# A change to a kernel

A Trainium2 kernel in raw Bass for eight cores. Each change is traced through the code before it is run; then its result is given, and at the end why.

## The inputs

From the reference program:

~~~python
D_MODEL = 1024
BATCH = 8
SEQ = 4096
DEPTH = 1
DEC_BATCH = 32
DEC_SEQ = 32
PAST_LEN = 2048
CHUNK = 64
N_PAST_CHUNKS = 8
N_BAND = N_PAST_CHUNKS + 1
D_CONV = D_MODEL // 2
D_ATT = D_MODEL - D_CONV
HEAD_DIM = 64
N_HEADS = D_ATT // HEAD_DIM
CONV_W = 3
REL_CLIP = 128
N_REL = 2 * REL_CLIP + 1
D_PLE = 256
EPS = 1e-6
SPLITS = (D_CONV, D_CONV, D_CONV, D_CONV, D_ATT, D_ATT, D_ATT, D_ATT)
D_IN = sum(SPLITS)
def setup_inputs(seed: int = 0) -> dict:
    key = jax.random.key(seed)
    ks = jax.random.split(key, 20)
    kv_win = min(N_PAST_CHUNKS * CHUNK, PAST_LEN)
    f32 = jnp.float32
    nrm = lambda k, shape, s: jax.random.normal(k, shape, f32) * s
    return {
        "x_prompt": nrm(ks[0], (BATCH, SEQ, D_MODEL), 1.0),
        "x_sample": nrm(ks[1], (DEC_BATCH, DEC_SEQ, D_MODEL), 1.0),
        "cache_k": nrm(ks[2], (DEPTH, DEC_BATCH, kv_win, N_HEADS, HEAD_DIM), 1.0),
        "cache_v": nrm(ks[3], (DEPTH, DEC_BATCH, kv_win, N_HEADS, HEAD_DIM), 1.0),
        "state_conv": nrm(ks[4], (DEPTH, DEC_BATCH, CONV_W - 1, D_CONV), 1.0),
        "p_prompt": nrm(ks[5], (DEPTH, BATCH, SEQ, D_PLE), 1.0),
        "p_sample": nrm(ks[6], (DEPTH, DEC_BATCH, DEC_SEQ, D_PLE), 1.0),
        "norm_in": 1.0 + nrm(ks[7], (DEPTH, D_MODEL), 0.02),
        "w_in": nrm(ks[8], (DEPTH, D_MODEL, D_IN), D_MODEL ** -0.5),
        "conv_w": nrm(ks[9], (DEPTH, CONV_W, D_CONV), CONV_W ** -0.5),
        "rel_bias": nrm(ks[10], (DEPTH, N_HEADS, N_REL), 0.5),
        "norm_conv": 1.0 + nrm(ks[11], (DEPTH, D_CONV), 0.02),
        "norm_att": 1.0 + nrm(ks[12], (DEPTH, D_ATT), 0.02),
        "w_out": nrm(ks[13], (DEPTH, D_CONV + D_ATT, D_MODEL), (D_CONV + D_ATT) ** -0.5),
        "ple_norm": 1.0 + nrm(ks[14], (DEPTH, D_MODEL), 0.02),
        "w_ple_gate": nrm(ks[15], (DEPTH, D_MODEL, D_MODEL), D_MODEL ** -0.5),
        "w_ple_proj": nrm(ks[16], (DEPTH, D_PLE, D_MODEL), D_PLE ** -0.5),
        "final_norm": 1.0 + nrm(ks[17], (D_MODEL,), 0.02),
    }
~~~

## The kernel

This version passes the check below. Parts that the changes do not touch are left out, as marked.

~~~python
import numpy as np
from contextlib import ExitStack
import concourse.bass as bass
import concourse.mybir as mybir
from concourse.bass_utils import run_bass_kernel_spmd
F32 = mybir.dt.float32
BF16 = mybir.dt.bfloat16
AF = mybir.ActivationFunctionType
ALU = mybir.AluOpType
D = 1024
NT = 33
SAMPLE = 32
EPS = 1e-6
N_CORES = 8
MASK = -1.0e30
RING = 6
XS = 6
XT = 4
GROUP = 4
NW = 82
CHUNK_OF = [i // 4 if i < 64 else 16 + (i - 64) // 2 for i in range(NW)]
NCHUNK = 25
CAST_BY = [("DVE", "ACT", "DVE", "POOL")[i % 4] if i < 64 else ("ACT", "DVE", "POOL", "DVE")[i % 4] for i in range(NW)]
PLACE = [0, 1, 2, 3, 4, 5] * 2 + [0, 1, 2, 3, 4, 5, 2, 3, 4, 5, 4, 5, 4]
KINDS = ("q", "k", "v", "h", "c", "a", "b", "z")
COL = {"h": 0, "b": 512, "c": 1024, "z": 1536, "q": 2048, "k": 2560, "v": 3072, "a": 3584}
W_IN = {k: 8 * i + 8 for i, k in enumerate(KINDS)}
W_OUT, W_P, W_G = 72, 74, 82
class Engine:
    def __init__(self, e):
        self.e, self.passed = e, {}
    def wait_ge(self, sem, n):
        if n > 0 and self.passed.get(sem.name, 0) < n:
            self.passed[sem.name] = n
            self.e.wait_ge(sem, n)
PERIOD = 26.0
FIRST = {"q": (13.0, 2.6), "k": (21.5, 1.8), "v": (31.0, 1.8), "a": (36.5, 12.0), "h": (46.0, 10.5), "c": (50.0, 10.5), "b": (54.0, 10.5), "z": (58.0, 10.5), "S": (28.5, 14.4), "st": (64.5, 10.5), "wo": (78.0, 10.0), "g": (95.0, 14.0)}
THEN = {"q": 0.0, "k": 3.25, "h": 6.5, "c": 9.75, "v": 13.0, "a": 16.25, "b": 19.5, "z": 22.75, "S": 11.3, "st": 32.0, "wo": 53.5, "g": 70.0}
APART = 3.6, 6.5
AFTER_S = 8.7
SECOND, RAMP = 94.0, 30.0
CAST_DUE = 10.0, 3.2
LOADER = "SP"
LAST = {n: {k: 0.0 for k in ("q", "k", "v", "h", "c", "a", "b", "z", "S", "st", "wo", "g")} for n in (29, 30, 31, 32)}
SLACK = {"x": 2.0, "ystore": 2.0, "Tx": 0.5, "fin": 0.5, "sqx": 0.0, "scx": 0.0, "TP": 0.1, "Tm": 0.0}
LATE = {'x': -26, 'sqx': -17, 'rx': -15, 'scx': -12, 'Tx': -9, 'q': 4.0, 'k': 4.0, 'v': 4.0, 'a': 3.0, 'sa': 4.5, 'h': 4.0, 'u': 4.0, 'b': 5.0, 'z': 3.0, 'sz': 4.5, 'sqc': 9.0, 'y': 2.0, 'sqa': 5.0, 'rd': 3.0, 'rr': 6.0, 'ys': 8.0, 'Ty': 9.0, 'sqm': 7.0, 'rm': 9.0, 'scm': 11.0, 'Tm': 13.0, 'sqf': 12.0, 'rf': 14.0, 'fin': 17.0, 'ystore': 19.0, 'm1': 4.0, 't': 3.0, 'gm': 5.0, 'gx': 7.0, 'm': 1.5, 'e': 3.0, 'TP': 4.0, 'hist': 8.0, 'taps': 8.0, 'pT': -12.0}
AHEAD, LAG, EARLY = 6.0, 0.14, 12.0
LENGTH = {"X": 0.7, "P": 1.79, "S": 0.58, "V": 0.31, "st": 0.12, "wo": 1.75, "g": 1.75, "p": 0.45,
          "sqx": 1.26, "scx": 1.16, "q": 0.6, "k": 0.6, "a": 0.61, "h": 0.6, "z": 0.61, "vf": 0.6, "sqc": 0.66, "sqa": 0.83, "e": 1.0, "sqm": 1.26, "scm": 1.16, "t": 0.6, "sqf": 1.26,
          "xT": 1.25, "mask": 0.4, "sm": 0.35, "tab": 3.0, "v": 0.7, "sa": 0.69, "u": 0.7, "taps": 4.0, "b": 0.7, "sz": 1.42, "m": 0.83, "y": 1.62, "rd": 0.16, "ys": 0.66, "m1": 0.76, "gm": 0.69, "fin": 1.3,
          "rx": 0.95, "hist": 0.2, "rr": 1.2, "rm": 0.95, "gx": 1.29, "rf": 0.95, "pT": 0.63, "gf": 2.9, "ck": 0.6, "cv": 0.6,
          "x": 0.46, "Tx": 1.32, "TP": 1.32, "Ty": 1.32, "Tm": 1.32, "ystore": 0.46, "ko": 0.46, "vo": 0.46, "co": 0.46, "rel": 0.46, "gain": 0.46}
FIXED = {"S": 0.4, "V": 0.1, "e": 0.35, "m": 0.15}
SLOW = (50.0, 1.35), (140.0, 1.12)
TRANSFER = {"L": 3.2, "gain": 1.6, "rel": 1.2, "x": 1.6, "Tx": 2.0, "TP": 1.27, "Ty": 1.0, "Tm": 2.0, "ystore": 1.6, "ko": 0.8, "vo": 0.8, "co": 0.3, "pT": 0.3, "ck": 0.9, "cv": 0.9}
BEFORE, AFTER = 0.6, 1.15
ENGINE = {}
for _e, _names in (("PE", "X P S V st wo g p"), ("ACT", "sqx scx q k a h z vf sqc sqa e sqm scm t sqf"), ("DVE", "xT mask sm tab v sa u taps b sz m y rd ys m1 gm fin"),
                   ("POOL", "rx hist rr rm gx rf pT gf ck cv"), ("SP", "x Tx TP Ty Tm ystore ko vo co")):
    for _n in _names.split():
        ENGINE[_n] = _e
READ_BY = {"q": "q", "k": "k", "v": "v", "a": "sa", "h": "h", "c": "u", "b": "b", "z": "sz", "st": "rd", "wo": "m1", "g": "t", "p": "gm"}
def keeps(n):
    return n >= NT - 5
def kv_index(n):
    return n - (NT - 5)
def tenant(c):
    return max((b for b in range(c) if PLACE[b] == PLACE[c]), default=None)
def due_times(n):
    if n < GROUP:
        t = {k: first + more * n for k, (first, more) in FIRST.items()}
        score, apart, stat, wo, g = t["S"], APART[0], t["st"], t["wo"], t["g"]
    else:
        b = SECOND + RAMP * min(n - GROUP, 2) + PERIOD * max(n - GROUP - 2, 0)
        early = LAST.get(n, {})
# ... lines 76 to 85 left out
def tile_work(n):
    d = due_times(n)
    P = {k: d["P", n, k] for k in KINDS}
    S, V3, st, wo, g = [d["S", n, j] for j in range(4)], d["V", n, 3], d["st", n, 0], d["wo", n, 0], d["g", n, 0]
    Tx = ("X", n - 2, 0) if n < GROUP else ("X", n - 2, 0) if n == GROUP else ("Tx", n - 1, 0)
    work = {
        ("x", n, 0): ([("ystore", n - XS, 0)], P["q"] + LATE["x"]), ("sqx", n, 0): ([("x", n, 0), Tx, ("rx", n - 2, 0)], P["q"] + LATE["sqx"]), ("rx", n, 0): ([("sqx", n, 0)], P["q"] + LATE["rx"]),
        ("scx", n, 0): ([("rx", n, 0)], P["q"] + LATE["scx"]),
        ("q", n, 0): ([("P", n, "q"), ("S", n - XT, 3)], P["q"] + LATE["q"]), ("k", n, 0): ([("P", n, "k"), ("S", n - 2, 3) if n >= RING else None, ("vo", n - 1, 0)], P["k"] + LATE["k"]),
        ("v", n, 0): ([("P", n, "v"), ("V", n - 2, 3) if n >= RING else None], P["v"] + LATE["v"]),
        ("a", n, 0): ([("P", n, "a"), EV], P["a"] + LATE["a"]), ("sa", n, 0): ([("a", n, 0), ("y", n - 2, 0)], P["a"] + LATE["sa"]),
# ... lines 97 to 109 left out
    else:
        work["Tx", n, 0] = ([("scx", n, 0), ("P", n - XT, "z")], P["q"] + LATE["Tx"])
    for h in range(2):
        w, e = d["wo", n, h], d["g", n, h]
        work["m1", n, h] = ([("wo", n, h), ("rr", n, 0)], w + LATE["m1"])
        work["t", n, h] = ([("g", n, h), ("gx", n - 1, h), ("sqf", n - 1, 0)], e + LATE["t"])
        work["gm", n, h] = ([("p", n, h), ("t", n, h)], e + LATE["gm"])
        work["gx", n, h] = ([("gm", n, h), ("scm", n, 0)], e + LATE["gx"])
    for h in range(8):
        j, s = h // 2, S[h // 2] + 0.8 * (h % 2)
        work["m", n, h] = ([("S", n, j)], s + LATE["m"])
        work["e", n, h] = ([("m", n, h)] + [("TP", n - (j < 2), (h - 4) % 8 // 2 * 2 + e) for e in range(2)], s + LATE["e"])
        work["TP", n, h] = ([("e", n, h), ("V", n, j - 2) if j > 1 else ("V", n - 1, j + 2)], s + LATE["TP"])
    if keeps(n):
        work["vf", n, 0] = ([("v", n, 0), ("ko", n, 0)], P["v"] + 6)
        work["ko", n, 0] = ([("k", n, 0)], P["k"] + 5)
        work["vo", n, 0] = ([("vf", n, 0)], P["v"] + 7)
    if n >= NT - 2:
        work["co", n, 0] = ([("hist", n, 0)], P["c"] + 12)
    if n == SAMPLE:
        work["sm", 0, 0] = ([("e", SAMPLE - 1, 7)], S[0])
    return work
EV = "ev"
def cast_before(n):
    return [("W", max(i for i in range(n) if CAST_BY[i] == e), 0) for e in ("DVE", "ACT", "POOL")]
def pe_needs(u):
    what, n, j = u
    if what == "X":
        return [("scx", n, 0), ("xT", n - 2, 0)]
    if what == "P":
        out = [("Tx", n, 0), ("xT", n, 0), ("P", n - 1, j), *cast_before(W_IN[j])]
        out += {"q": [("S", n - XT, 3)], "k": [("S", n - 2, 3)], "v": [("V", n - 2, 3)], "a": [("V", n - 2, 3), ("P", n, "c")], "h": [("P", n - 1, "c")], "c": [("P", n, "h"), ("P", n - 3, "z")], "b": [("P", n, "c"), ("P", n - 1, "z")], "z": [("wo", n - 2, 1)]}.get(j, [])
        if j == "z":
            out += [("P", n, k) for k in KINDS if k != "z"]
        return out
    if what == "S":
        return [("e", n, 2 * j - 1) if j else ("e", n - 1, 7), ("q", n, 0), ("k", n, 0), ("tab", 0, 0), ("mask", 0, 0)] + ([("ck", s, j) for s in range(4)] + [("sm", 0, 0)] if n == SAMPLE else [])
    if what == "V":
        return [("TP", n, 2 * j), ("TP", n, 2 * j + 1), ("v", n, 0), ("V", n, j - 1) if j else ("y", n - 1, 0)] + ([("cv", s, j) for s in range(4)] if n == SAMPLE else [])
    if what == "st":
        return [("sqc", n, 0), ("wo", n - 2, 1)]
    if what == "wo":
        return [("Ty", n, 0), ("sz", n, 0), ("wo", n, 0) if j else ("wo", n - 1, 1), *cast_before(W_OUT)]
    if what == "g":
        return [("Tm", n, 0), ("p", n, 0) if j else ("p", n - 1, 1), ("gx", n - 2, 1), *cast_before(W_G)]
    return [("g", n, j), ("pT", n, 0), *cast_before(W_P)]
def make_plan():
    work = {}
    for n in range(NT):
        for u, due in due_times(n).items():
            work[u] = ("PE", LENGTH[u[0]], pe_needs(u), due, due - AHEAD if n >= GROUP else 0.0)
        for u, (follows, due) in tile_work(n).items():
            work[u] = (ENGINE[u[0]], LENGTH[u[0]], follows, due, due - EARLY if u[0] in ("x", "sqx") and n >= GROUP else 0.0)
# ... lines 163 to 169 left out
        work[u] = ("SP", 0.45, [], i - 40.0, 0.0)
# ... lines 171 to 177 left out
        for what, unit in (("ck", "S"), ("cv", "V")):
# ... lines 179 to 184 left out
    free = {"PE": 2.0, "ACT": 2.5, "DVE": 6.6, "POOL": 5.8, "SP": 1.0}
    orders, end, start, turns, uses = {e: [] for e in free}, {}, {}, [], []
    count, followers, ready = {}, {}, {e: [] for e in free}
    for u, (engine, _, follows, *_) in work.items():
        names = {f for f in follows if f is not None and f != EV and f in work}
        count[u] = len(names)
        for f in names:
            followers.setdefault(f, []).append(u)
        if not names:
            ready[engine].append(u)
    rings, coming, left, clock = {"SP": [], "ACT": [], "POOL": []}, [], {}, 0.0
    def length(u):
        t, f = work[u][1], FIXED.get(u[0])
        if f is not None and u[1] < GROUP:
            t = f + (t - f) * (u[1] + 1) / 5
        if u[0] == "TP" or work[u][0] != "PE":
            return t
        return t * next((more for until, more in SLOW if free["PE"] < until), 1.0)
    def landed(u, t):
        end[u] = t
        for f in followers.get(u, ()):
            count[f] -= 1
            if not count[f]:
                ready[work[f][0]].append(f)
    def transfers(until):
# ... lines 210 to 212 left out
        if busy:
            t = min(t, clock + len(busy) * min(left[r[0]] for r in busy))
        if t > until or t == 1e9:
            return False
        for r in busy:
            left[r[0]] -= (t - clock) / len(busy)
        clock = max(clock, t)
        for r in busy:
            if left[r[0]] < 1e-6:
                u = r.pop(0)
                landed(u, t + AFTER + (1.4 if u[0] == "pT" else 0.0))
        while coming and coming[0][0] <= t:
            _, u = coming.pop(0)
            left[u] = TRANSFER[u[0]] * (min(u[1] + 1, 5) / 5 if u[0] == "TP" else 1.0)
            rings[work[u][0]].append(u)
        return True
    def at(u):
        engine, _, follows, _, early = work[u]
        t = max([free[engine], early] + [end[f] + (0.0 if work[f][0] == engine else LAG) + SLACK.get(u[0], 0.0) for f in follows if f in end])
        if u[0] in ("P", "st", "wo", "g", "p") and len(turns) >= 3:
            before = turns[-3]
            reads = [(READ_BY[before[2] if before[0] == "P" else before[0]], before[1], 0 if before[0] in ("P", "st") else before[2])]
            if before[0] == "P" and before[2] == "v" and keeps(before[1]):
                reads.append(("vf", before[1], 0))
            for r in reads:
                if r not in end:
                    return None
                t = max(t, end[r] + LAG)
        if EV in follows and len(uses) >= 2:
            n, k = uses[-2]
            r = ({"a": "sa", "h": "u", "z": "sz"}[k], n, 0)
            if r not in end:
                return None
            t = max(t, end[r] + LAG)
        return t
    while sum(map(len, orders.values())) < len(work):
        best = None
        for engine, units in ready.items():
# ... lines 251 to 258 left out
        t, engine, u = best
# ... lines 260 to 262 left out
        free[engine] = t + length(u)
# ... lines 264 to 275 left out
ORDERS, START, END, TURNS, EV_USES = make_plan()
PE_ORDER, ACT_ORDER, DVE_ORDER, POOL_ORDER, SP_ORDER = (ORDERS[e] for e in ("PE", "ACT", "DVE", "POOL", "SP"))
TURN_NO = {u: i for i, u in enumerate(TURNS)}
EV_NO = {u: i for i, u in enumerate(EV_USES)}
def keys_from(n):
    return 128 * max(0, 4 - n)
def key_pieces(n):
    out = []
    for b in range(keys_from(n) // 128, 5):
        r = ((n - 4 + b) % RING) * 128
        if out and out[-1][0] + out[-1][1] == 128 * b and out[-1][2] + out[-1][1] == r and 128 * b != 512:
            out[-1][1] += 128
        else:
            out.append([128 * b, 128, r])
    return out
CHUNKS = ((0, 0, 576), (64, 64, 640))
def half_of(n):
    return n % 2 if n < GROUP else 0
def build_program():
    nc = bass.Bass("TRN2", target_bir_lowering=False, dynamic_dma_scratch_size=4096)
    di = lambda n, s: nc.dram_tensor(n, s, F32, kind="ExternalInput").ap()
    do = lambda n, s: nc.dram_tensor(n, s, F32, kind="ExternalOutput").ap()
    xa = di("xa", [NT * 128, 1024]); pa = di("pa", [NT, 128, 256])
    ck = di("ck", [4, 128, 2048]); cv = di("cv", [4, 128, 2048])
# ... lines 300 to 304 left out
    with es:
        sbt = lambda n, s, d: es.enter_context(nc.sbuf_tensor(n, s, d))
# ... lines 307 to 310 left out
        T = sbt("T", [128, 4, 2, 192], BF16)
        KT = sbt("KT", [128, 4, RING * 128], BF16)
        V = sbt("V", [128, RING, 512], BF16)
        KC = sbt("KC", [128, 2, 2048], BF16)
        VC = sbt("VC", [128, 2, 2048], BF16)
        QT = sbt("QT", [128, XT, 4, 128], BF16)
# ... lines 317 to 325 left out
        Pe = sbt("Pe", [128, 2, 2, 640], BF16)
        PT = sbt("PT", [128, 2, 2, 5, 128], BF16)
# ... lines 328 to 331 left out
        pT = sbt("pT", [128, 2, 2, 128], BF16)
        gf = sbt("gf", [128, 1024], F32)
        sqc = sbt("sqc", [128, 512], BF16)
# ... lines 335 to 349 left out
        scores_ps = es.enter_context(nc.psum_tensor("scores", [128, 2, 1024], F32))
        pv_ps = es.enter_context(nc.psum_tensor("pv", [128, 512], F32))
        banks = [es.enter_context(nc.psum_tensor(f"bk{i}", [128, 512], F32)) for i in range(3)]
# ... lines 353 to 355 left out
        sem = lambda n: es.enter_context(nc.semaphore(n))
# ... lines 357 to 368 left out
        s_S, s_max, s_exp, s_rc, s_PV, s_pvd, s_y32, s_sqa, s_ys, s_yT = (sem("a_" + n) for n in ("S", "max", "exp", "rc", "PV", "pvd", "y32", "sqa", "ys", "yT"))
        s_PT = [sem(f"a_PT{i}") for i in range(2)]
# ... lines 371 to 378 left out
        PE, ACT, DVE, POOL, SP = (Engine(x) for x in (nc.tensor, nc.scalar, nc.vector, nc.gpsimd, nc.sync))
        T_, S_, V_, G_, Y_ = nc.tensor, nc.scalar, nc.vector, nc.gpsimd, nc.sync
# ... lines 381 to 386 left out
        def place_of(c):
            k = PLACE[c]
            if k < 4:
                return (Wout, Wg)[k // 2][:, 4 * (k % 2):4 * (k % 2) + 4, :].rearrange("p a b -> p (a b)").bitcast(F32)
            return (KC, VC)[k - 4][:].rearrange("p a b -> p (a b)").bitcast(F32)
        def stage(i):
            c = CHUNK_OF[i]
            k, width = i - CHUNK_OF.index(c), 512 if i < 64 else 1024
            return place_of(c)[:, width * k:width * k + width]
        def wait_weights(E, n):
            E.wait_ge(s_wact, CAST_BY[:n].count("ACT"))
            E.wait_ge(s_wdve, CAST_BY[:n].count("DVE"))
            E.wait_ge(s_wpool, CAST_BY[:n].count("POOL"))
        def load(E, c):
            if tenant(c) is not None:
                wait_weights(E, NW - CHUNK_OF[::-1].index(tenant(c)))
            E.e.dma_start(out=place_of(c), in_=wa[128 * c:128 * c + 128, :]).then_inc(s_wst[PLACE[c]], 16)
        def landing(i):
            c = CHUNK_OF[i]
            return s_wst[PLACE[c]], 16 * PLACE[:c + 1].count(PLACE[c])
        def ev_of(n, k):
            return ev[:, EV_NO[n, k] % 2, :]
        def wait_ev(E, n, k):
            i = EV_NO[n, k] - 2
            if i >= 0:
                b, kind = EV_USES[i]
                E.wait_ge({"a": s_a, "h": s_u, "z": s_yc}[kind], b + 1)
        def bank_of(unit):
            return banks[TURN_NO[unit] % 3]
# ... lines 416 to 430 left out
        def x_turn(n):
            return (n - GROUP) // 2 + 1
        def pe_program():
            def transpose_x(n):
                PE.wait_ge(s_scx, n + 1)
                PE.wait_ge(s_g32, 3)
                PE.wait_ge(s_xTd, n - 1)
                for d in range(8):
                    i = T_.matmul(scores_ps[:, n % 2, 128 * d:128 * d + 128], lhsT=xsb[:, n % 2, 128 * d:128 * d + 128], rhs=ident, start=True, stop=True, skip_group_check=True)
                i.then_inc(s_X, 1)
# ... lines 441 to 459 left out
            def scores(n, j):
                PE.wait_ge(s_q, n + 1)
                PE.wait_ge(s_k, n + 1)
                PE.wait_ge(s_exp, 2 * (4 * n + j))
                if n in (0, SAMPLE):
                    PE.wait_ge(s_mask, 2 if n else 1)
# ... lines 466 to 468 left out
                Q = QT[:, n % XT, j, :]
# ... lines 470 to 483 left out
                else:
# ... lines 485 to 492 left out
                    for w in range(2):
                        for p, a, b in ((0, 384, 512), (64, 512, 640), (0, 512, 576), (64, 448, 512)):
                            for e in range(2):
                                if a >= keys_from(n):
                                    t, r = a - 384 - p, slice(64 * e, 64 * e + 64)
                                    i = T_.matmul(scores_ps[p:p + 64, e, a:b], lhsT=both[r], rhs=T[r, j, w, t:t + b - a], start=False, stop=(w == 1), skip_group_check=True, tile_position=(64 * e, p))
                i.then_inc(s_S, 1)
            def products(n, j):
                PE.wait_ge(s_PT[j % 2], 32 * ((4 * n + j) // 2 + 1))
                PE.wait_ge(s_v, n + 1)
                PE.wait_ge(s_pvd, n)
                if n == SAMPLE:
                    PE.wait_ge(s_cv[j % 2], 64 * (j // 2 + 1))
                for e in range(2):
                    c = 128 * j + 64 * e
                    if n == SAMPLE:
                        for t in range(4):
                            for s in range(4):
                                T_.matmul(pv_ps[32 * s:32 * s + 32, c:c + 64], lhsT=PT[:, j % 2, e, t, 32 * s:32 * s + 32], rhs=VC[:, j % 2, 512 * s + 128 * t + 64 * e:512 * s + 128 * t + 64 * e + 64],
                                          start=(t == 0), stop=False, skip_group_check=True, tile_position=(0, 32 * s))
                        i = T_.matmul(pv_ps[:, c:c + 64], lhsT=PT[:, j % 2, e, 4, :], rhs=V[:, n % RING, c:c + 64], start=False, stop=True, skip_group_check=True)
                    else:
                        b0 = keys_from(n) // 128
                        for b in range(b0, 5):
                            i = T_.matmul(pv_ps[:, c:c + 64], lhsT=PT[:, j % 2, e, b, :], rhs=V[:, (n - 4 + b) % RING, c:c + 64],
                                          start=(b == b0), stop=(b == 4), skip_group_check=True)
                i.then_inc(s_PV, 1)
            def statistics(n):
                wait_turn(("st", n, 0))
                bank = bank_of(("st", n, 0))
                PE.wait_ge(s_sqc, n + 1)
                for j in range(4):
                    i = T_.matmul(bank[:, 0:1], lhsT=sqc[:, 128 * j:128 * j + 128], rhs=ones[:, 0:1], start=(j == 0), stop=(j == 3), skip_group_check=True)
                i.then_inc(s_st, 1)
            def out_project(n, h):
                wait_turn(("wo", n, h))
                bank = bank_of(("wo", n, h))
                if n == 0:
                    wait_weights(PE, W_OUT)
                PE.wait_ge(s_yc, n + 1)
                for j in range(4):
                    T_.matmul(bank[:], lhsT=yc[:, n % 2, 128 * j:128 * j + 128], rhs=Wout[:, j, 512 * h:512 * h + 512], start=(j == 0), stop=False)
                PE.wait_ge(s_yT, 16 * (n + 1))
                for j in range(4):
                    i = T_.matmul(bank[:], lhsT=yaT[:, n % 2, j, :], rhs=Wout[:, 4 + j, 512 * h:512 * h + 512], start=False, stop=(j == 3))
                i.then_inc(s_wo, 1)
            def gate(n, h):
                wait_turn(("g", n, h))
                bank = bank_of(("g", n, h))
                if n == 0:
                    wait_weights(PE, W_G)
                PE.wait_ge(s_mT, 16 * (n + 1))
                for d in range(8):
                    i = T_.matmul(bank[:], lhsT=xs1T[:, n % 2, d, :], rhs=Wg[:, d, 512 * h:512 * h + 512], start=(d == 0), stop=(d == 7))
                i.then_inc(s_g, 1)
            def embed(n, h):
                wait_turn(("p", n, h))
                bank = bank_of(("p", n, h))
                if n == 0:
                    wait_weights(PE, W_P)
                PE.wait_ge(s_pT[n % 2], 16 * (n // 2 + 1))
                for c in range(2):
                    i = T_.matmul(bank[:], lhsT=pT[:, n % 2, c, :], rhs=Wp[:, c, 512 * h:512 * h + 512], start=(c == 0), stop=(c == 1))
                i.then_inc(s_p, 1)
# ... lines 557 to 574 left out
        def act_program():
            def cast(i):
                dst, gain, d = weights[i]
                ACT.wait_ge(*landing(i))
                if gain == "p":
                    S_.mul(out=dst, in_=stage(i), mul=0.5).then_inc(s_wact, 1)
                else:
                    ACT.wait_ge(s_g32, 2)
                    if gain in "yg":
                        wait_weights(ACT, 64 if gain == "y" else W_OUT)
                    g = {"q": gq, "in": gin, "y": gy, "g": gple}[gain]
                    S_.activation(out=dst, in_=stage(i), func=AF.Copy, scale=g[:, d:d + 1]).then_inc(s_wact, 1)
            def square_x(n):
                ACT.wait_ge(s_x[n % XS], 16 * (n // XS + 1))
                if n <= GROUP:
                    ACT.wait_ge(s_X, n - 1)
                else:
                    ACT.wait_ge(s_xT[(n - 1) % 2], 16 * x_turn(n - 1))
                ACT.wait_ge(s_rx, n - 1)
                ACT.wait_ge(s_cst, 2)
                S_.activation(out=xsb[:, half_of(n)], in_=xr[:, n % XS, :], func=AF.Square, accum_out=st[:, n % 2, 0:1]).then_inc(s_sqx, 1)
            def scale_x(n):
                ACT.wait_ge(s_rx, n + 1)
                ACT.wait_ge(s_sqx, n + 1)
                S_.activation(out=xsb[:, half_of(n)], in_=xr[:, n % XS, :], func=AF.Copy, scale=st[:, n % 2, 1:2]).then_inc(s_scx, 1)
            def queries(n):
                ACT.wait_ge(s_P["q"], n + 1)
                ACT.wait_ge(s_S, 4 * (n - XT + 1))
                S_.copy(out=QT[:, n % XT], in_=bank_of(("P", n, "q"))[:].rearrange("p (j t) -> p j t", t=128)).then_inc(s_q, 1)
            def keys(n):
                ACT.wait_ge(s_P["k"], n + 1)
                if n >= RING:
                    ACT.wait_ge(s_S, 4 * (n - 1))
                bank = bank_of(("P", n, "k"))
                c = 128 * (n % RING)
                S_.copy(out=KT[:, :, c:c + 128], in_=bank[:].rearrange("p (j t) -> p j t", t=128)).then_inc(s_k, 1)
                if keeps(n):
                    ACT.wait_ge(s_vo, 16 * kv_index(n))
                    S_.copy(out=kvst, in_=bank[:]).then_inc(s_kf, 1)
            def values_full(n):
                if keeps(n):
                    ACT.wait_ge(s_v, n + 1)
                    ACT.wait_ge(s_ko, 16 * (kv_index(n) + 1))
                    S_.copy(out=kvst, in_=bank_of(("P", n, "v"))[:]).then_inc(s_vf, 1)
            def tanh_a(n):
                ACT.wait_ge(s_P["a"], n + 1)
                wait_ev(ACT, n, "a")
                S_.activation(out=ev_of(n, "a"), in_=bank_of(("P", n, "a"))[:], func=AF.Tanh, scale=0.5).then_inc(s_ta, 1)
            def copy_h(n):
                ACT.wait_ge(s_P["h"], n + 1)
                wait_ev(ACT, n, "h")
                S_.copy(out=ev_of(n, "h"), in_=bank_of(("P", n, "h"))[:]).then_inc(s_h, 1)
            def tanh_z(n):
                ACT.wait_ge(s_P["z"], n + 1)
                wait_ev(ACT, n, "z")
                S_.activation(out=ev_of(n, "z"), in_=bank_of(("P", n, "z"))[:], func=AF.Tanh, scale=0.5).then_inc(s_tz, 1)
            def square_conv(n):
                ACT.wait_ge(s_yc, n + 1)
                ACT.wait_ge(s_X, GROUP)
                ACT.wait_ge(s_st, n)
                S_.activation(out=sqc[:], in_=yc[:, n % 2, :], func=AF.Square).then_inc(s_sqc, 1)
            def square_att(n):
                ACT.wait_ge(s_y32, n + 1)
                if n < GROUP:
                    ACT.wait_ge(s_X, GROUP)
                else:
                    ACT.wait_ge(s_ys, n)
                junk = xsb[:, 1, 0:512] if n < GROUP else y32[:, (n + 1) % 2].bitcast(BF16)[:, 0:512]
                S_.activation(out=junk, in_=y32[:, n % 2], func=AF.Square, accum_out=st[:, n % 2, 8:9]).then_inc(s_sqa, 1)
            def exponential(n, h):
                j, e = h // 2, h % 2
                lo = keys_from(n)
                ACT.wait_ge(s_max, 8 * n + h + 1)
                ACT.wait_ge(s_PT[j % 2], 32 * ((4 * n + j) // 2))
                ACT.wait_ge(s_cst, 2)
                S_.activation(out=Pe[:, j % 2, e, lo:640], in_=scores_ps[:, e, lo:640], func=AF.Exp, bias=nm[:, n % 2, h:h + 1],
                              accum_out=su[:, n % 2, h:h + 1]).then_inc(s_exp, 1)
            def square_m(n):
                ACT.wait_ge(s_m1, 2 * n + 2)
                ACT.wait_ge(s_mT, 16 * n)
                S_.activation(out=x1b, in_=xr[:, n % XS, :], func=AF.Square, accum_out=st[:, n % 2, 2:3]).then_inc(s_sqm, 1)
            def scale_m(n):
                ACT.wait_ge(s_rm, n + 1)
                ACT.wait_ge(s_sqm, n + 1)
                S_.activation(out=x1b, in_=xr[:, n % XS, :], func=AF.Copy, scale=st[:, n % 2, 3:4]).then_inc(s_scm, 1)
            def tanh_g(n, h):
                ACT.wait_ge(s_g, 2 * n + h + 1)
                ACT.wait_ge(s_gx, 2 * n + h - 1)
                ACT.wait_ge(s_sqf, n)
                S_.activation(out=gt[:, h], in_=bank_of(("g", n, h))[:], func=AF.Tanh, scale=0.5).then_inc(s_gt, 1)
            def square_f(n):
                ACT.wait_ge(s_gx, 2 * n + 2)
                S_.activation(out=gt[:, 0].bitcast(BF16), in_=xr[:, n % XS, :], func=AF.Square, accum_out=st[:, n % 2, 4:5]).then_inc(s_sqf, 1)
# ... lines 668 to 704 left out
        def dve_program():
            def cast(i):
                dst, gain, d = weights[i]
                DVE.wait_ge(*landing(i))
                if gain == "p":
                    V_.tensor_scalar(out=dst, in0=stage(i), scalar1=0.5, scalar2=None, op0=ALU.mult).then_inc(s_wdve, 1)
                    return
                DVE.wait_ge(s_g32, 2)
                if gain in "yg":
                    wait_weights(DVE, 64 if gain == "y" else W_OUT)
                g = {"q": gq, "in": gin, "y": gy, "g": gple}[gain]
                V_.tensor_scalar(out=dst, in0=stage(i), scalar1=g[:, d:d + 1], scalar2=None, op0=ALU.mult).then_inc(s_wdve, 1)
            def copy_x(n):
                DVE.wait_ge(s_X, n + 1)
                V_.tensor_copy(out=xsT[:, n].rearrange("p c t -> p (c t)"), in_=scores_ps[:, n % 2, :]).then_inc(s_xTd, 1)
            def mask():
                DVE.wait_ge(s_xTd, GROUP)
                V_.memset(scores_ps[64:128, :, 0:64], MASK)
                V_.memset(scores_ps[0:64, :, 576:640], MASK).then_inc(s_mask, 1)
            def mask_streams():
                DVE.wait_ge(s_exp, 8 * SAMPLE)
                V_.memset(scores_ps[:, :, 512:640], MASK).then_inc(s_mask, 1)
            def bias_table():
                DVE.wait_ge(s_tab, 16)
                for j in range(4):
                    i = V_.tensor_scalar(out=rst[:, j, :], in0=rst[:, j, :], scalar1=sml[:, 132 + j:133 + j], scalar2=None, op0=ALU.subtract)
                i.then_inc(s_tab2, 1)
                DVE.wait_ge(s_tab2, 1)
                V_.tensor_copy(out=T[:, :, 0, :], in_=rst).then_inc(s_tab2, 1)
                DVE.wait_ge(s_tab2, 2)
                V_.tensor_tensor(out=T[:, :, 1, :], in0=rst, in1=T[:, :, 0, :], op=ALU.subtract).then_inc(s_tab2, 1)
            def values(n):
                DVE.wait_ge(s_P["v"], n + 1)
                if n >= RING:
                    DVE.wait_ge(s_PV, 4 * (n - 1))
                V_.tensor_copy(out=V[:, n % RING, :], in_=bank_of(("P", n, "v"))[:]).then_inc(s_v, 1)
            def silu_a(n):
                DVE.wait_ge(s_ta, n + 1)
                DVE.wait_ge(s_y32, n - 1)
                V_.scalar_tensor_tensor(out=zas[:, n % 2, :], in0=ev_of(n, "a"), scalar=1.0, in1=bank_of(("P", n, "a"))[:], op0=ALU.add, op1=ALU.mult).then_inc(s_a, 1)
            def conv_in(n):
# ... lines 746 to 755 left out
                else:
                    view = lambda a: a.rearrange("p (j t) -> p j t", t=128)
                    V_.tensor_tensor(out=u[:, n % 2, :, 2:130], in0=view(bank[:]), in1=view(h), op=ALU.mult).then_inc(s_u, 1)
            def taps(n):
                if n == SAMPLE:
                    w = u[:, 0].rearrange("p j (s t) -> p j s t", t=34)
# ... lines 762 to 779 left out
            def conv_gate(n):
                DVE.wait_ge(s_P["b"], n + 1)
                DVE.wait_ge(s_taps, n + 1)
                V_.tensor_tensor(out=ca[:], in0=bank_of(("P", n, "b"))[:], in1=ca[:], op=ALU.mult).then_inc(s_b, 1)
            def silu_z(n):
                z = ev_of(n, "z")
                DVE.wait_ge(s_tz, n + 1)
                V_.scalar_tensor_tensor(out=z, in0=z, scalar=1.0, in1=bank_of(("P", n, "z"))[:], op0=ALU.add, op1=ALU.mult).then_inc(s_z, 1)
                DVE.wait_ge(s_z, n + 1)
                DVE.wait_ge(s_b, n + 1)
                DVE.wait_ge(s_wo, 2 * (n - 1))
                DVE.wait_ge(s_sqc, n - 1)
                V_.tensor_tensor(out=yc[:, n % 2, :], in0=z, in1=ca[:], op=ALU.mult).then_inc(s_yc, 1)
            def row_max(n, h):
                j, e = h // 2, h % 2
                DVE.wait_ge(s_S, 4 * n + j + 1)
                DVE.wait_ge(s_exp, 8 * n + h - 16)
                V_.tensor_reduce(out=nm[:, n % 2, h:h + 1], in_=scores_ps[:, e, keys_from(n):640], axis=mybir.AxisListType.X, op=ALU.max, negate=True).then_inc(s_max, 1)
            def attention_out(n):
                DVE.wait_ge(s_exp, 8 * n + 8)
                V_.reciprocal(out=su[:, n % 2, :], in_=su[:, n % 2, :]).then_inc(s_rc, 1)
                DVE.wait_ge(s_PV, 4 * n + 4)
                DVE.wait_ge(s_a, n + 1)
                DVE.wait_ge(s_rc, n + 1)
                DVE.wait_ge(s_ys, n - 1)
                DVE.wait_ge(s_sqa, n)
                heads = lambda a: a.rearrange("p (h f) -> p h f", f=64)
                V_.tensor_tensor(out=heads(y32[:, n % 2]), in0=heads(pv_ps[:]), in1=su[:, n % 2].unsqueeze(2).to_broadcast([128, 8, 64]), op=ALU.mult).then_inc(s_pvd, 1)
                DVE.wait_ge(s_pvd, n + 1)
                V_.tensor_tensor(out=y32[:, n % 2], in0=y32[:, n % 2], in1=zas[:, n % 2], op=ALU.mult).then_inc(s_y32, 1)
            def conv_statistics(n):
                DVE.wait_ge(s_st, n + 1)
                DVE.wait_ge(s_m1, 2 * (n - 1))
                V_.tensor_scalar(out=st[:, n % 2, 6:8], in0=bank_of(("st", n, 0))[:, 0:1].to_broadcast([128, 2]), scalar1=float(2048 * EPS), scalar2=None, op0=ALU.add).then_inc(s_rd, 1)
            def scale_att(n):
                DVE.wait_ge(s_rr, n + 1)
                DVE.wait_ge(s_yT, 16 * n)
                V_.tensor_scalar(out=yb[:], in0=y32[:, n % 2], scalar1=st[:, n % 2, 8:9], scalar2=st[:, n % 2, 7:8], op0=ALU.mult, op1=ALU.mult).then_inc(s_ys, 1)
            def add_out(n, h):
                X = xr[:, n % XS, 512 * h:512 * h + 512]
                DVE.wait_ge(s_wo, 2 * n + h + 1)
                DVE.wait_ge(s_rr, n + 1)
                DVE.wait_ge(s_scx, n + 1)
                V_.scalar_tensor_tensor(out=X, in0=bank_of(("wo", n, h))[:], scalar=st[:, n % 2, 6:7], in1=X, op0=ALU.mult, op1=ALU.add).then_inc(s_m1, 1)
            def final(n):
                X = xr[:, n % XS, :]
                DVE.wait_ge(s_rf, n + 1)
                DVE.wait_ge(s_gx, 2 * n + 2)
                DVE.wait_ge(s_gf32, 1)
                V_.scalar_tensor_tensor(out=X, in0=X, scalar=st[:, n % 2, 5:6], in1=gf[:], op0=ALU.mult, op1=ALU.mult).then_inc(s_fin, 1)
            def gated_embed(n, h):
                DVE.wait_ge(s_p, 2 * n + h + 1)
                DVE.wait_ge(s_gt, 2 * n + h + 1)
                V_.scalar_tensor_tensor(out=gt[:, h], in0=gt[:, h], scalar=1.0, in1=bank_of(("p", n, h))[:], op0=ALU.add, op1=ALU.mult).then_inc(s_gm, 1)
# ... lines 834 to 836 left out
            V_.memset(cst[:, 3:4], 0.5)
            V_.memset(cst[:, 4:5], -0.5)
            V_.memset(cst[:, 5:6], float(2048 * EPS))
            V_.memset(u[:, 0, :, 0:2], 0.0).then_inc(s_cst, 1)
            V_.memset(st[:], 0.0).then_inc(s_cst, 1)
            V_.memset(ident, 0.0).then_inc(s_id, 1)
            DVE.wait_ge(s_small, 16)
            V_.tensor_scalar(out=g32[:, 0:8], in0=sml[:, 0:8], scalar1=32.0, scalar2=None, op0=ALU.mult)
            V_.tensor_scalar(out=g32[:, 8:16], in0=sml[:, 16:24], scalar1=32.0, scalar2=None, op0=ALU.mult)
            V_.tensor_scalar(out=g32[:, 16:24], in0=sml[:, 8:16], scalar1=float(512.0 ** 0.5), scalar2=None, op0=ALU.mult).then_inc(s_g32, 1)
            V_.tensor_scalar(out=gq[:], in0=sml[:, 0:8], scalar1=4.0, scalar2=None, op0=ALU.mult).then_inc(s_g32, 1)
            DVE.wait_ge(s_id, 1)
            for p in (0, 64):
# ... lines 850 to 889 left out
        def pool_program():
            def rsqrt(n, c, done, half, full):
                POOL.wait_ge(done, n + 1)
                G_.tensor_tensor(out=st[:, n % 2, c + 1:c + 2], in0=st[:, n % 2, c:c + 1], in1=cst[:, 0:1], op=ALU.add).then_inc(half, 1)
                POOL.wait_ge(half, n + 1)
                G_.tensor_tensor(out=st[:, n % 2, c + 1:c + 2], in0=st[:, n % 2, c + 1:c + 2], in1=cst[:, 2:3], op=ALU.pow).then_inc(full, 1)
            def rsqrt_branches(n):
                c = st[:, n % 2, 8:9]
                POOL.wait_ge(s_sqa, n + 1)
                G_.tensor_tensor(out=c, in0=c, in1=cst[:, 5:6], op=ALU.add).then_inc(s_ra0, 1)
                POOL.wait_ge(s_ra0, n + 1)
                POOL.wait_ge(s_rd, n + 1)
                G_.tensor_tensor(out=st[:, n % 2, 6:9], in0=st[:, n % 2, 6:9], in1=cst[:, 2:5], op=ALU.pow).then_inc(s_rr, 1)
# ... lines 903 to 917 left out
            def add_embed(n, h):
                X = xr[:, n % XS, 512 * h:512 * h + 512]
                POOL.wait_ge(s_gm, 2 * n + h + 1)
                POOL.wait_ge(s_scm, n + 1)
                G_.tensor_tensor(out=X, in0=X, in1=gt[:, h], op=ALU.add).then_inc(s_gx, 1)
            def final_gain():
                POOL.wait_ge(s_gf, 16)
                G_.tensor_scalar(out=gf[:], in0=gf[:], scalar1=32.0, scalar2=None, op0=ALU.mult).then_inc(s_gf32, 1)
            def load_p(n):
                POOL.wait_ge(s_p, 2 * (n - 1))
                G_.dma_start(out=pT[:, n % 2].rearrange("p c t -> p (c t)"), in_=pa[n]).then_inc(s_pT[n % 2], 16)
            def cache_keys(s, j):
                wait_weights(POOL, NW)
                if j >= 2:
                    POOL.wait_ge(s_S, 4 * SAMPLE + j - 1)
                G_.dma_start(out=KC[:, j % 2, 512 * s:512 * s + 512], in_=ck[j, :, 512 * s:512 * s + 512]).then_inc(s_ck[j % 2], 16)
            def cache_values(s, j):
                wait_weights(POOL, NW)
                if j >= 2:
                    POOL.wait_ge(s_PV, 4 * SAMPLE + j - 1)
                G_.dma_start(out=VC[:, j % 2, 512 * s:512 * s + 512], in_=cv[j, :, 512 * s:512 * s + 512]).then_inc(s_cv[j % 2], 16)
            def cast(i):
                dst, gain, d = weights[i]
                POOL.wait_ge(*landing(i))
                if gain == "p":
                    G_.tensor_scalar(out=dst, in0=stage(i), scalar1=0.5, scalar2=None, op0=ALU.mult).then_inc(s_wpool, 1)
                    return
                POOL.wait_ge(s_g32, 2)
                if gain in "yg":
                    wait_weights(POOL, 64 if gain == "y" else W_OUT)
                g = {"q": gq, "in": gin, "y": gy, "g": gple}[gain]
                G_.tensor_scalar(out=dst, in0=stage(i), scalar1=g[:, d:d + 1], scalar2=None, op0=ALU.mult).then_inc(s_wpool, 1)
# ... lines 950 to 973 left out
        def sp_program():
            def load_x(n):
                k = n % XS
                SP.wait_ge(s_out[k], 16 * (n // XS))
                if n == 0:
                    Y_.dma_start(out=sml[:], in_=small).then_inc(s_small, 16)
                Y_.dma_start(out=xr[:, k, :], in_=xa[128 * n:128 * n + 128, :]).then_inc(s_x[k], 16)
            def transpose_x(n):
                SP.wait_ge(s_scx, n + 1)
                SP.wait_ge(s_P["z"], n - XT + 1)
                Y_.dma_start_transpose(out=xsT[:, n % XT], in_=xsb[:, half_of(n)]).then_inc(s_xT[n % 2], 16)
            def transpose_P(n, h):
                j, e = h // 2, h % 2
                lo = keys_from(n)
                SP.wait_ge(s_exp, 8 * n + h + 1)
                SP.wait_ge(s_PV, 4 * n + j - 1)
                Y_.dma_start_transpose(out=PT[:, j % 2, e, lo // 128:5, :], in_=Pe[:, j % 2, e, lo:640]).then_inc(s_PT[j % 2], 16)
            def transpose_y(n):
                SP.wait_ge(s_ys, n + 1)
                SP.wait_ge(s_wo, 2 * (n - 1))
                Y_.dma_start_transpose(out=yaT[:, n % 2], in_=yb[:]).then_inc(s_yT, 16)
            def transpose_m(n):
                SP.wait_ge(s_scm, n + 1)
                SP.wait_ge(s_g, 2 * (n - 1))
                Y_.dma_start_transpose(out=xs1T[:, n % 2], in_=x1b).then_inc(s_mT, 16)
            def store_y(n):
                SP.wait_ge(s_fin, n + 1)
                Y_.dma_start(out=ya_[128 * n:128 * n + 128, :], in_=xr[:, n % XS, :]).then_inc(s_out[n % XS], 16)
            def store_keys(n):
                SP.wait_ge(s_kf, kv_index(n) + 1)
                Y_.dma_start(out=ko[kv_index(n)], in_=kvst).then_inc(s_ko, 16)
            def store_values(n):
                SP.wait_ge(s_vf, kv_index(n) + 1)
                Y_.dma_start(out=vo[kv_index(n)], in_=kvst).then_inc(s_vo, 16)
            def store_conv(n):
                SP.wait_ge(s_cso, 2 if n == SAMPLE else 1)
                if n == SAMPLE:
                    Y_.dma_start(out=csn, in_=cso[:, 8:40]).then_inc(s_co, 16)
                else:
                    Y_.dma_start(out=cp, in_=cso[:, 0:8]).then_inc(s_co, 16)
            def load_bias():
                Y_.dma_start(out=rst.rearrange("p j x -> p (j x)"), in_=rel).then_inc(s_tab, 16)
            def load_gain():
                Y_.dma_start(out=gf[:], in_=bass.AP(final_norm.tensor, 0, [[0, 128], [1, 1024]])).then_inc(s_gf, 16)
            for what, n, j in SP_ORDER:
                if what == "x":
                    load_x(n)
                elif what == "L":
                    load(SP, n)
                elif what == "rel":
                    load_bias()
                elif what == "gain":
                    load_gain()
                elif what == "Tx":
                    transpose_x(n)
                elif what == "TP":
                    transpose_P(n, j)
                elif what == "Ty":
                    transpose_y(n)
                elif what == "Tm":
                    transpose_m(n)
                elif what == "ystore":
                    store_y(n)
                elif what == "ko":
                    store_keys(n)
                elif what == "vo":
                    store_values(n)
                else:
                    store_conv(n)
            for k in range(XS):
                SP.wait_ge(s_out[k], 16 * len(range(k, NT, XS)))
            SP.wait_ge(s_ko, 16 * 5)
            SP.wait_ge(s_vo, 16 * 5)
            SP.wait_ge(s_co, 32)
        sp_program()
        pool_program()
# ... lines 1050 to 1053 left out
_NC_CACHE = {}
def kernel(x_prompt, x_sample, cache_k, cache_v, state_conv, p_prompt, p_sample, norm_in, w_in, conv_w, rel_bias,
# ... lines 1056 to 1065 left out
    rel = heads[:, :, distance].transpose(1, 2, 0, 3).reshape(128, 768)
    far = np.repeat(heads[:, :, 256].T, 64, axis=0)
    both = np.tile(np.eye(64, dtype=np.float32), (2, 1))
# ... lines 1069 to 1073 left out
    taps = f(conv_w)[0].reshape(3, 4, 128).transpose(2, 1, 0).reshape(128, 12)
# ... lines 1075 to 1089 left out
    R = res.results
# ... lines 1091 to 1093 left out
    ko = [R[c]["ko"].reshape(5, 128, 4, 128).transpose(0, 3, 2, 1).reshape(5, 128, 512) for c in range(N_CORES)]
    vo = [R[c]["vo"].reshape(5, 128, 512) for c in range(N_CORES)]
# ... lines 1096 to 1103 left out
~~~

## The check

Each version is built for the chip and then run in the instruction-level simulator with its race detector on. The run must end, and the outputs must be finite and agree with the reference within bounds. A version can fail by a data race, a semaphore race, a deadlock, NaN or inf, wrong values, a read of memory that it has not written, or a refusal by the build. The simulator fills memory that was never written with NaN and refuses most reads of bytes that still belong to an earlier tile.

## Change 1, to the kernel above

~~~diff
--- before.py
+++ after.py
@@ -42,21 +42,21 @@
 CAST_DUE = 10.0, 3.2
 LOADER = "SP"
 LAST = {n: {k: 0.0 for k in ("q", "k", "v", "h", "c", "a", "b", "z", "S", "st", "wo", "g")} for n in (29, 30, 31, 32)}
-SLACK = {"x": 2.0, "ystore": 2.0, "Tx": 0.5, "fin": 0.5, "sqx": 0.0, "scx": 0.0, "TP": 0.1, "Tm": 0.0}
-LATE = {'x': -26, 'sqx': -17, 'rx': -15, 'scx': -12, 'Tx': -9, 'q': 4.0, 'k': 4.0, 'v': 4.0, 'a': 3.0, 'sa': 4.5, 'h': 4.0, 'u': 4.0, 'b': 5.0, 'z': 3.0, 'sz': 4.5, 'sqc': 9.0, 'y': 2.0, 'sqa': 5.0, 'rd': 3.0, 'rr': 6.0, 'ys': 8.0, 'Ty': 9.0, 'sqm': 7.0, 'rm': 9.0, 'scm': 11.0, 'Tm': 13.0, 'sqf': 12.0, 'rf': 14.0, 'fin': 17.0, 'ystore': 19.0, 'm1': 4.0, 't': 3.0, 'gm': 5.0, 'gx': 7.0, 'm': 1.5, 'e': 3.0, 'TP': 4.0, 'hist': 8.0, 'taps': 8.0, 'pT': -12.0}
+SLACK = {"x": 2.0, "ystore": 2.0, "Tx": 0.5, "fin": 0.5, "sqx": 0.0, "scx": 0.0, "TQ": 0.1, "Tm": 0.0}
+LATE = {'x': -26, 'sqx': -17, 'rx': -15, 'scx': -12, 'Tx': -9, 'q': 4.0, 'k': 4.0, 'v': 4.0, 'a': 3.0, 'sa': 4.5, 'h': 4.0, 'u': 4.0, 'b': 5.0, 'z': 3.0, 'sz': 4.5, 'sqc': 9.0, 'y': 2.0, 'sqa': 5.0, 'rd': 3.0, 'rr': 6.0, 'ys': 8.0, 'Ty': 9.0, 'sqm': 7.0, 'rm': 9.0, 'scm': 11.0, 'Tm': 13.0, 'sqf': 12.0, 'rf': 14.0, 'fin': 17.0, 'ystore': 19.0, 'm1': 4.0, 't': 3.0, 'gm': 5.0, 'gx': 7.0, 'm': 1.5, 'e': 3.0, 'TQ': 4.0, 'hist': 8.0, 'taps': 8.0, 'pT': -12.0}
 AHEAD, LAG, EARLY = 6.0, 0.14, 12.0
 LENGTH = {"X": 0.7, "P": 1.79, "S": 0.58, "V": 0.31, "st": 0.12, "wo": 1.75, "g": 1.75, "p": 0.45,
           "sqx": 1.26, "scx": 1.16, "q": 0.6, "k": 0.6, "a": 0.61, "h": 0.6, "z": 0.61, "vf": 0.6, "sqc": 0.66, "sqa": 0.83, "e": 1.0, "sqm": 1.26, "scm": 1.16, "t": 0.6, "sqf": 1.26,
           "xT": 1.25, "mask": 0.4, "sm": 0.35, "tab": 3.0, "v": 0.7, "sa": 0.69, "u": 0.7, "taps": 4.0, "b": 0.7, "sz": 1.42, "m": 0.83, "y": 1.62, "rd": 0.16, "ys": 0.66, "m1": 0.76, "gm": 0.69, "fin": 1.3,
           "rx": 0.95, "hist": 0.2, "rr": 1.2, "rm": 0.95, "gx": 1.29, "rf": 0.95, "pT": 0.63, "gf": 2.9, "ck": 0.6, "cv": 0.6,
-          "x": 0.46, "Tx": 1.32, "TP": 1.32, "Ty": 1.32, "Tm": 1.32, "ystore": 0.46, "ko": 0.46, "vo": 0.46, "co": 0.46, "rel": 0.46, "gain": 0.46}
+          "x": 0.46, "Tx": 1.32, "TQ": 1.32, "Ty": 1.32, "Tm": 1.32, "ystore": 0.46, "ko": 0.46, "vo": 0.46, "co": 0.46, "rel": 0.46, "gain": 0.46}
 FIXED = {"S": 0.4, "V": 0.1, "e": 0.35, "m": 0.15}
 SLOW = (50.0, 1.35), (140.0, 1.12)
-TRANSFER = {"L": 3.2, "gain": 1.6, "rel": 1.2, "x": 1.6, "Tx": 2.0, "TP": 1.27, "Ty": 1.0, "Tm": 2.0, "ystore": 1.6, "ko": 0.8, "vo": 0.8, "co": 0.3, "pT": 0.3, "ck": 0.9, "cv": 0.9}
+TRANSFER = {"L": 3.2, "gain": 1.6, "rel": 1.2, "x": 1.6, "Tx": 2.0, "TQ": 1.7, "Ty": 1.0, "Tm": 2.0, "ystore": 1.6, "ko": 0.8, "vo": 0.8, "co": 0.3, "pT": 0.3, "ck": 0.9, "cv": 0.9}
 BEFORE, AFTER = 0.6, 1.15
 ENGINE = {}
 for _e, _names in (("PE", "X P S V st wo g p"), ("ACT", "sqx scx q k a h z vf sqc sqa e sqm scm t sqf"), ("DVE", "xT mask sm tab v sa u taps b sz m y rd ys m1 gm fin"),
-                   ("POOL", "rx hist rr rm gx rf pT gf ck cv"), ("SP", "x Tx TP Ty Tm ystore ko vo co")):
+                   ("POOL", "rx hist rr rm gx rf pT gf ck cv"), ("SP", "x Tx TQ Ty Tm ystore ko vo co")):
     for _n in _names.split():
         ENGINE[_n] = _e
 READ_BY = {"q": "q", "k": "k", "v": "v", "a": "sa", "h": "h", "c": "u", "b": "b", "z": "sz", "st": "rd", "wo": "m1", "g": "t", "p": "gm"}
@@ -118,8 +118,9 @@
     for h in range(8):
         j, s = h // 2, S[h // 2] + 0.8 * (h % 2)
         work["m", n, h] = ([("S", n, j)], s + LATE["m"])
-        work["e", n, h] = ([("m", n, h)] + [("TP", n - (j < 2), (h - 4) % 8 // 2 * 2 + e) for e in range(2)], s + LATE["e"])
-        work["TP", n, h] = ([("e", n, h), ("V", n, j - 2) if j > 1 else ("V", n - 1, j + 2)], s + LATE["TP"])
+        work["e", n, h] = ([("m", n, h)] + [("TQ", n - (j < 2), (j - 2) % 4)], s + LATE["e"])
+        if h % 2:
+            work["TQ", n, j] = ([("e", n, h - 1), ("e", n, h), ("V", n, j - 2) if j > 1 else ("V", n - 1, j + 2)], s + LATE["TQ"])
     if keeps(n):
         work["vf", n, 0] = ([("v", n, 0), ("ko", n, 0)], P["v"] + 6)
         work["ko", n, 0] = ([("k", n, 0)], P["k"] + 5)
@@ -145,7 +146,7 @@
     if what == "S":
         return [("e", n, 2 * j - 1) if j else ("e", n - 1, 7), ("q", n, 0), ("k", n, 0), ("tab", 0, 0), ("mask", 0, 0)] + ([("ck", s, j) for s in range(4)] + [("sm", 0, 0)] if n == SAMPLE else [])
     if what == "V":
-        return [("TP", n, 2 * j), ("TP", n, 2 * j + 1), ("v", n, 0), ("V", n, j - 1) if j else ("y", n - 1, 0)] + ([("cv", s, j) for s in range(4)] if n == SAMPLE else [])
+        return [("TQ", n, j), ("v", n, 0), ("V", n, j - 1) if j else ("y", n - 1, 0)] + ([("cv", s, j) for s in range(4)] if n == SAMPLE else [])
     if what == "st":
         return [("sqc", n, 0), ("wo", n - 2, 1)]
     if what == "wo":
@@ -197,7 +198,7 @@
         t, f = work[u][1], FIXED.get(u[0])
         if f is not None and u[1] < GROUP:
             t = f + (t - f) * (u[1] + 1) / 5
-        if u[0] == "TP" or work[u][0] != "PE":
+        if work[u][0] != "PE":
             return t
         return t * next((more for until, more in SLOW if free["PE"] < until), 1.0)
     def landed(u, t):
@@ -223,12 +224,12 @@
                 landed(u, t + AFTER + (1.4 if u[0] == "pT" else 0.0))
         while coming and coming[0][0] <= t:
             _, u = coming.pop(0)
-            left[u] = TRANSFER[u[0]] * (min(u[1] + 1, 5) / 5 if u[0] == "TP" else 1.0)
+            left[u] = TRANSFER[u[0]]
             rings[work[u][0]].append(u)
         return True
     def at(u):
         engine, _, follows, _, early = work[u]
-        t = max([free[engine], early] + [end[f] + (0.0 if work[f][0] == engine else LAG) + SLACK.get(u[0], 0.0) for f in follows if f in end])
+        t = max([free[engine], early] + [end[f] + (0.0 if work[f][0] == engine else LAG) + (SLACK.get(u[0], 0.0) if u[1] >= GROUP else 0.0) for f in follows if f in end])
         if u[0] in ("P", "st", "wo", "g", "p") and len(turns) >= 3:
             before = turns[-3]
             reads = [(READ_BY[before[2] if before[0] == "P" else before[0]], before[1], 0 if before[0] in ("P", "st") else before[2])]
@@ -498,7 +499,7 @@
                                     i = T_.matmul(scores_ps[p:p + 64, e, a:b], lhsT=both[r], rhs=T[r, j, w, t:t + b - a], start=False, stop=(w == 1), skip_group_check=True, tile_position=(64 * e, p))
                 i.then_inc(s_S, 1)
             def products(n, j):
-                PE.wait_ge(s_PT[j % 2], 32 * ((4 * n + j) // 2 + 1))
+                PE.wait_ge(s_PT[j % 2], 16 * ((4 * n + j) // 2 + 1))
                 PE.wait_ge(s_v, n + 1)
                 PE.wait_ge(s_pvd, n)
                 if n == SAMPLE:
@@ -645,7 +646,7 @@
                 j, e = h // 2, h % 2
                 lo = keys_from(n)
                 ACT.wait_ge(s_max, 8 * n + h + 1)
-                ACT.wait_ge(s_PT[j % 2], 32 * ((4 * n + j) // 2))
+                ACT.wait_ge(s_PT[j % 2], 16 * ((4 * n + j) // 2))
                 ACT.wait_ge(s_cst, 2)
                 S_.activation(out=Pe[:, j % 2, e, lo:640], in_=scores_ps[:, e, lo:640], func=AF.Exp, bias=nm[:, n % 2, h:h + 1],
                               accum_out=su[:, n % 2, h:h + 1]).then_inc(s_exp, 1)
@@ -982,12 +983,10 @@
                 SP.wait_ge(s_scx, n + 1)
                 SP.wait_ge(s_P["z"], n - XT + 1)
                 Y_.dma_start_transpose(out=xsT[:, n % XT], in_=xsb[:, half_of(n)]).then_inc(s_xT[n % 2], 16)
-            def transpose_P(n, h):
-                j, e = h // 2, h % 2
-                lo = keys_from(n)
-                SP.wait_ge(s_exp, 8 * n + h + 1)
+            def transpose_P(n, j):
+                SP.wait_ge(s_exp, 8 * n + 2 * j + 2)
                 SP.wait_ge(s_PV, 4 * n + j - 1)
-                Y_.dma_start_transpose(out=PT[:, j % 2, e, lo // 128:5, :], in_=Pe[:, j % 2, e, lo:640]).then_inc(s_PT[j % 2], 16)
+                Y_.dma_start_transpose(out=PT[:, j % 2].rearrange("p e b t -> p (e b) t"), in_=Pe[:, j % 2].rearrange("p e k -> p (e k)")).then_inc(s_PT[j % 2], 16)
             def transpose_y(n):
                 SP.wait_ge(s_ys, n + 1)
                 SP.wait_ge(s_wo, 2 * (n - 1))
@@ -1026,7 +1025,7 @@
                     load_gain()
                 elif what == "Tx":
                     transpose_x(n)
-                elif what == "TP":
+                elif what == "TQ":
                     transpose_P(n, j)
                 elif what == "Ty":
                     transpose_y(n)
~~~

### Trace

1. The hunks, in the diff's order.
   - `SLACK`, `LATE`, `LENGTH`, `TRANSFER`, `ENGINE`: the plan's name `TP` becomes `TQ`, and its transfer time goes from 1.27 to 1.7.
   - `tile_work`: `e` now follows one `("TQ", n - (j < 2), (j - 2) % 4)`. `TQ` is made once per head pair j, at odd h, and follows both `e` of the pair and a `V`.
   - `pe_needs`, case "V": `("TQ", n, j)` replaces two `TP`.
   - `length`, `transfers`, `at`: the `TP` special cases go. `SLACK` now applies only for `u[1] >= GROUP`.
   - `products` and `exponential`: the counts on `s_PT[j % 2]` go from 32 to 16 per use.
   - `transpose_P(n, j)`: one DMA transpose of `Pe[:, j % 2]` into `PT[:, j % 2]`. It waits on `s_exp` and `s_PV`, and `lo` is gone.
   - The SP dispatch tests "TQ".

2. Plan names. Could a `TP` left behind break the plan? Followers are filtered by `f in work`, and `at` uses `if f in end`, so an unknown name would be dropped rather than raise an error. The printed uses (`e`, "V", dispatch, `ENGINE`) are all renamed. If "TQ" missed its branch, the dispatch would fall through to `store_conv`, but `elif what == "TQ"` catches it. Parts of `make_plan` and `tile_work` are left out, so any further use there is unknown.

3. Does the new plan have a cycle? For n=5, j=0: `e(5,0)` follows `m(5,0)` and `TQ(4,2)`; `TQ(5,0)` follows `e(5,0)`, `e(5,1)` and `V(4,2)`; `V(5,0)` follows `TQ(5,0)`. For j=2: `e(5,4)` follows `TQ(5,0)`, and `TQ(5,2)` follows `V(5,0)`. For n=0, j=0: `TQ(-1,2)` and `V(-1,2)` are not in `work` and are dropped. Every edge points backwards in (n, j). `e(n,1)` needs no `TQ` of its own pair, so pairing both heads closes no loop. The last tile, n=32, has the same edges.

4. Counts on `s_PT`. Each parity receives one +16 per pair. `products(n, j)` waits for `16 * ((4 * n + j) // 2 + 1)`:
   - n=0, j=0: 16 on semaphore 0, the first increment.
   - n=0, j=2: 32, the second.
   - n=5, j=1: (21//2+1)=11, giving 176. Semaphore 1 has received two per tile for five tiles plus one, which is 11.
   - n=32, j=3: 131//2+1=66, giving 1056, and two for each of 33 tiles is 66.

   The counts agree. Can two DMAs on one semaphore be in flight and fill each other's count? For `TQ(n, j+2)` to be issued, SP needs `s_exp` for that pair, and `exponential` for it first waits for `16 * ((4 * n + j) // 2)`. At n=0, j=2 that is 16, the full increment of `TQ(0,0)`. So at most one is in flight per parity. The Trainium skill warns that two DMAs sharing a semaphore can satisfy a wait early; these waits prevent it.

5. Overwriting `Pe`. `exponential(n, h)` writes `Pe[:, j % 2, e, lo:640]` after that same wait, for both e. Is the second half safe while the pair's transpose is outstanding? SP waits `s_exp >= 8 * n + 2 * j + 2`. At n=0, j=0 that is 2, which means heads 0 and 1 are both done. At n=32, j=3 it is 264, which equals 33*8. The transpose starts after both writes, and the next writer waits for its completion.

6. Overwriting `PT`. `SP.wait_ge(s_PV, 4 * n + j - 1)` at n=1, j=0 is 3, meaning products (0,0), (0,1) and (0,2) are done. Product (0,2) was the last reader of `PT[:, 0]`. At n=0, j=2 it is 1, product (0,0). The transpose writes both e halves, and `products` reads both e before its single increment, so this count covers the wider write.

7. Shapes and legality. `Pe[:, j % 2]` is [128, 2, 640], with e stepping 640 and a contiguous inner run, so `p (e k)` is [128, 1280]. `PT[:, j % 2]` is [128, 2, 5, 128], with e stepping 640 = 5*128, so `p (e b) t` is [128, 10, 128]. Column 640*e+128*b+t goes to block 5*e+b, which matches `PT[:, j % 2, e, b, :]`. The dtype is bf16, the partitions number 128, and the destination is SBUF. SP is an HWDGE queue, which the Trainium skill requires for a plain DMA transpose. All printed transposes are issued from SP, so they form one stream. Whether ten blocks exceed a builder limit the Trainium skill does not say; eight are already used for `xsT`.

8. Moved read: who has written the bytes? The old source was `Pe[:, j % 2, e, lo:640]`, exactly the range `exponential` writes. The new source is the whole of `Pe[:, j % 2]`. By `keys_from(n) = 128 * max(0, 4 - n)`, lo is 512, 384, 256, 128 and 0 for n = 0 to 4. At n=0, j=0 the two exponentials write columns 512 to 639 of `Pe[:, 0, 0]` and `Pe[:, 0, 1]`, and `transpose_P(0, 0)` then reads columns 0 to 639 of both. Columns 0 to 511, 1024 bytes per partition in each e, have no earlier write in the printed code.

9. Is there another writer? `Pe` is its own `sbt("Pe", [128, 2, 2, 640], BF16)`. `place_of` stages weights in `Wout`, `Wg`, `KC` and `VC`, not in `Pe`. The printed memsets cover `cst`, `u`, `st`, `ident` and the scores. The diff adds none. The views `rst`, `kvst`, `x1b` and `ident` are defined in left-out lines, and parts of the setup in `pool_program` and of the DVE program are left out too; none of them is printed as touching `Pe`. The old version never needed those columns before n=4, so it gave no reason to fill them.

10. Would the garbage reach an output? `products(0, j)` starts at `b0 = 4` and `products(1, j)` at 3, so blocks 0 to b0-1 of `PT` are not consumed. At n=4 `lo` is 0 and each slot is fully written. The accumulation is therefore clean, and the outputs would be numerically right if the read were tolerated. The check, however, lists a read of memory not yet written as a failure in itself, and the DMA's source bytes are exactly such memory.

11. `SLACK` for early tiles: with `u[1] < GROUP` the addend is 0, which moves planned starts and possibly orders. Runtime order still rests on the printed waits. `TURN_NO` and `EV_NO` come from the same plan, so bank choices move with it. `wait_turn` is left out and cannot be checked.

12. Weighing. The handshakes on `s_PT`, `s_exp` and `s_PV`, the block mapping and the plan edges all hold. The remaining fault is the first transpose of tile 0, which reads 512 unwritten columns in each of two heads. It occurs on every schedule, well before any output. The forecast is a failure by reading never-written memory, with NaN on the way as the neighbouring description. The doubt is an unseen initialisation of `Pe`, or a simulator that lets unused NaN move through a DMA.

Verdict before the run: it reads memory that it has not written, or goes out of bounds (chance of passing: 27 in 100).

### Result

The version read memory that it had not written, or went out of bounds.

~~~text
RuntimeError: Attempt to read data for sbuf tensor Pe (id: 25) accessed memory that's partially uninitialized
~~~

## Trying a fix

Steps 8 and 9 found it: the message's tensor `Pe` is the source of the widened `transpose_P`, partially uninitialized below `lo`. One fill of columns 0 to 511 must precede it; `row_max(0, 0)`, after its `s_S` wait, also follows start-up uses of any aliased view.

~~~diff
--- before.py
+++ after.py
@@ -795,4 +795,6 @@
                 j, e = h // 2, h % 2
                 DVE.wait_ge(s_S, 4 * n + j + 1)
+                if n == 0 and h == 0:
+                    V_.memset(Pe[:, :, :, 0:512], 0.0)
                 DVE.wait_ge(s_exp, 8 * n + h - 16)
                 V_.tensor_reduce(out=nm[:, n % 2, h:h + 1], in_=scores_ps[:, e, keys_from(n):640], axis=mybir.AxisListType.X, op=ALU.max, negate=True).then_inc(s_max, 1)
~~~

The fill comes before the first `s_max` increment, `exponential(0, 0)` waits for that, and SP waits for `s_exp`, so the transpose finds columns 0 to 511 filled and 512 to 639 written. Tile 0 writes none of the filled columns; later tiles follow through `s_max`. No count changes. Remaining risks are the detector's view of an unsignalled memset, which `mask` already relies on, and a second fault in the replanned order. Chance of passing: 85 in 100.

The patched version passed the check.

The run confirms that filling columns 0 to 511 satisfies the check with the paired transpose kept; it was not run on a chip. The fill only quiets the check, for in tiles 0 to 3 `products` skips every block below `lo`, and those blocks alone would hold unwritten bytes. Its place guesses at aliases in left-out lines and puts the fill ahead of the first maximum; the setup memsets before the `s_cst` signals are another place, provided that no left-out line uses these bytes at start-up. "Must precede" is too strong: the bounded `lo:640` read needs no fill.

## Why change 1 failed

The check's rule decides the case: a DMA transpose's read of SBUF bytes that were never written fails, whether or not anything uses the values. The old transpose was protected by its lower bound, since it read `in_=Pe[:, j % 2, e, lo:640]` and `exponential` had written exactly that range.

The values below `lo` were never needed, because `products` starts at `b0 = keys_from(n) // 128`. By that code a chip would move unused bytes and give the same outputs. No chip run is shown.

The trace in hindsight. The forecast was right, and step 8 decided it. One sentence of step 9 is false as worded: the old version did need some of those columns before n = 4, since it read from column 384 at n = 1, from 256 at n = 2 and from 128 at n = 3, each time after that tile's exponentials had written them. Its conclusion, that the old version gave no reason to fill them beforehand, stands. In step 3, "Every edge points backwards in (n, j)" is too strong, because the edges from `e` to `TQ` and from `TQ` to `V` stay within one pair; they run in one direction, so they close no cycle. In step 1, only `length` and `transfers` lose a `TP` special case; `at` had none and gains the test `u[1] >= GROUP`. Step 12 names the first transpose of tile 0 as the remaining fault, but `transpose_P(0, 1)` reads the other slot of `Pe` in the same unfilled state. Recounted: the waits in step 4 (16, 32, 176, 1056), those in step 5 (2 and 264) and those in step 6 (3 and 1) follow from the printed expressions.

Step 9 rested partly on left-out setup lines; the message settles that nothing had filled all the bytes read. It also settles the doubt in step 12 whether unused bytes might pass through a DMA unnoticed. The doubt in step 7 about a limit on ten blocks closes too: the build got as far as a run, and the patched version passes with the same transpose.

To carry over. When a change merges transfers and drops a lower bound such as `lo`, compare the new source range with what the producers have written on the first trips, even where the consumer skips the extra blocks.
